# A change to a kernel

A Trainium2 kernel in Tile. Each change is traced through the code before it is run; then its result is given, and at the end why.

## The inputs

From the reference program:

~~~python
D_MODEL = 1024
BATCH = 1
SEQ = 2048
DEPTH = 1
CHUNK = 64
QBLOCK = 128
HEAD_DIM = 64
MIX_WIDTH = D_MODEL
A_HEADS = 4
A_WIDTH = A_HEADS * 2 * HEAD_DIM
B_HEADS = 8
B_WIDTH = B_HEADS * HEAD_DIM
IN_WIDTH = 6 * 512
D_FF = ((8 * D_MODEL // 3 + 255) // 256) * 256
PLE_DIM = 256
ROPE_THETA = 10000.0
LN_EPS = 1e-5
DEEPNORM_ALPHA = (2.0 * DEPTH) ** 0.25
DEEPNORM_BETA = (8.0 * DEPTH) ** -0.25
kernel_name = "hymba_diff_stickbreak_deepnorm_encoder"
_first_inputs = setup_inputs
_narrow_inputs = setup_inputs
~~~

The reference program's inputs, by name, type and shape:

~~~text
x: float32 [1, 2048, 1024]
p: float32 [1, 1, 2048, 256]
ln_emb_g: float32 [1024]
ln_emb_b: float32 [1024]
w_in: float32 [1, 1024, 3072]
lam_q1: float32 [1, 64]
lam_k1: float32 [1, 64]
lam_q2: float32 [1, 64]
lam_k2: float32 [1, 64]
subln_g: float32 [1, 128]
w_out: float32 [1, 1024, 1024]
ln1_g: float32 [1, 1024]
ln1_b: float32 [1, 1024]
w_ffn_gate: float32 [1, 1024, 2816]
w_ffn_up: float32 [1, 1024, 2816]
w_ffn_down: float32 [1, 2816, 1024]
ln2_g: float32 [1, 1024]
ln2_b: float32 [1, 1024]
w_ple_gate: float32 [1, 1024, 1024]
b_ple_gate: float32 [1, 1024]
w_ple_proj: float32 [1, 256, 1024]
ln3_g: float32 [1, 1024]
ln3_b: float32 [1, 1024]
~~~

## The kernel

This version passes the check below.

~~~python
import math
from contextlib import ExitStack
import numpy as np
import concourse.bass as bass
import concourse.tile as tile
from concourse import mybir
from concourse.masks import make_identity
F32 = mybir.dt.float32
F32R = mybir.dt.float32r
BF16 = mybir.dt.bfloat16
AF = mybir.ActivationFunctionType
ALU = mybir.AluOpType
AX = mybir.AxisListType
PSUM = bass.MemoryType.PSUM
DRAM = bass.MemoryType.DRAM
S = 2048
D = 1024
KT = D // 128
FF = 2816
NF = FF // 128
PLE = 256
TG = 512
NTG = S // TG
EPS = 1e-5
ALPHA = 2.0 ** 0.25
NEG = -1e30
LAM_INIT = 0.8 - 0.6 * math.exp(-0.3 * 0)
RS = 2.0 ** -11
def trunk(tc, ctx, a, out):
    nc = tc.nc
    vec, act, pe, pool, sync = nc.vector, nc.scalar, nc.tensor, nc.gpsimd, nc.sync
    def f(t):
        return t.bitcast(F32)
    const = ctx.enter_context(tc.tile_pool(name="const", bufs=1))
    dram = ctx.enter_context(tc.tile_pool(name="scratch", bufs=1, space=DRAM))
    h0_d = dram.tile([S, D], F32, name="h0_d")
    qA_d = dram.tile([8, 2, 64, S], F32, name="qA_d")
    kA_d = dram.tile([8, 2, 64, S], F32, name="kA_d")
    qB_d = dram.tile([8, 2, 64, S], F32, name="qB_d")
    kB_d = dram.tile([8, 2, 64, S], F32, name="kB_d")
    vA_d = dram.tile([S, 4, 2, 128], F32, name="vA_d")
    vB_d = dram.tile([S, 8, 2, 64], F32, name="vB_d")
    mix_d = dram.tile([KT, 128, S], F32, name="mix_d")
    hT_d = dram.tile([NTG, KT, 128, 2, TG], F32, name="hT_d")
    ident = const.tile([128, 128], F32, name="ident")
    make_identity(nc, ident)
    identb = const.tile([128, 128], BF16, name="identb")
    vec.tensor_copy(identb, ident)
    maskA = const.tile([128, 64], BF16, name="maskA")
    pool.memset(maskA, 0.0)
    pool.memset(maskA[0:64], NEG)
    maskB = const.tile([128, 128], BF16, name="maskB")
    pool.memset(maskB, 0.0)
    pool.affine_select(out=maskB, in_=maskB, pattern=[[-1, 128]], base=-1, channel_multiplier=1,
                       compare_op=ALU.is_ge, fill=NEG)
    mhalf = const.tile([128, 4], F32, name="mhalf")
    pool.memset(mhalf, -0.5)
    epst = const.tile([128, 1], F32, name="epst")
    pool.memset(epst, EPS)
    ones = const.tile([128, 128], F32, name="ones")
    pool.memset(ones, 1.0)
    neglam = const.tile([128, 1], F32, name="neglam")
    gs2 = const.tile([128, 1], F32, name="gs2")
    with tc.tile_pool(name="lamp", bufs=1) as lp:
        lam = lp.tile([128, 4, 64], F32, name="lam")
        for j, n in enumerate(("lam_q1", "lam_k1", "lam_q2", "lam_k2")):
            sync.dma_start(out=lam[:, j], in_=a[n].to_broadcast([128, 64]))
        pr = lp.tile([128, 2, 64], F32, name="pr")
        vec.tensor_tensor(out=pr, in0=lam[:, 0:4:2], in1=lam[:, 1:4:2], op=ALU.mult)
        sm = lp.tile([128, 2], F32, name="sm")
        vec.tensor_reduce(out=sm, in_=pr, axis=AX.X, op=ALU.add)
        ee = lp.tile([128, 2], F32, name="ee")
        act.activation(out=ee, in_=sm, func=AF.Exp)
        vec.tensor_tensor(out=neglam, in0=ee[:, 1:2], in1=ee[:, 0:1], op=ALU.subtract)
        vec.tensor_scalar(out=neglam, in0=neglam, scalar1=-LAM_INIT, scalar2=None, op0=ALU.add)
        gcol = lp.tile([128, 1], F32, name="gcol")
        sync.dma_start(out=gcol, in_=a["subln_g"])
        vec.tensor_scalar(out=gs2, in0=gcol, scalar1=(1.0 - LAM_INIT) * RS, scalar2=None, op0=ALU.mult)
    def mm3(ps, lh, ll, rh, rl, first, last):
        pe.matmul(ps, lh, rh, start=first, stop=False)
        pe.matmul(ps, lh, rl, start=False, stop=False)
        pe.matmul(ps, ll, rh, start=False, stop=last)
    def split(src, hi, lo, lo_eng=None, scale=None, early=0):
        if early:
            with tc.high_priority(early):
                return split(src, hi, lo, lo_eng, scale)
        if scale is None:
            act.activation(out=hi, in_=src, func=AF.Copy)
            (lo_eng or vec).tensor_tensor(out=lo, in0=src, in1=f(hi), op=ALU.subtract)
        else:
            act.activation(out=hi, in_=src, func=AF.Copy, scale=scale)
            (lo_eng or vec).scalar_tensor_tensor(out=lo, in0=src, scalar=scale, in1=f(hi),
                                                 op0=ALU.mult, op1=ALU.subtract)
    def load_gb(gp, *names):
        res = []
        for name in names:
            hs = []
            for i in range(2):
                t = gp.tile([128, 512], F32, name="gb", tag="gb")
                sync.dma_start(out=t, in_=a[name][:, 512 * i:512 * i + 512].to_broadcast([128, 512]))
                hs.append(t)
            res.append(hs)
        return res
    def layer_norm(sp, src, dst, g, b):
        st = sp.tile([128, 2, 6], F32, name="st", tag="st")
        for j in range(2):
            vec.bn_stats(out=st[:, j], in_=src[:, 512 * j:512 * j + 512])
        mv = sp.tile([128, 2], F32, name="mv", tag="mv")
        vec.bn_aggr(out=mv, in_=st)
        rstd = sp.tile([128, 2], F32, name="rstd", tag="rstd")
        pool.tensor_tensor(out=rstd[:, 1:2], in0=mv[:, 1:2], in1=epst, op=ALU.add)
        pool.tensor_tensor(out=rstd[:, 0:1], in0=rstd[:, 1:2], in1=mhalf[:, 0:1], op=ALU.pow)
        hs = [slice(0, 512), slice(512, 1024)]
        for j in range(2):
            vec.scalar_tensor_tensor(out=src[:, hs[j]], in0=src[:, hs[j]], scalar=mv[:, 0:1], in1=g[j],
                                     op0=ALU.subtract, op1=ALU.mult)
        for j in range(2):
            vec.scalar_tensor_tensor(out=dst[:, hs[j]], in0=src[:, hs[j]], scalar=rstd[:, 0:1], in1=b[j],
                                     op0=ALU.mult, op1=ALU.add)
    def to_T(tp, tag, hp, src_tiles, res):
        for k in range(KT):
            ps = tp.tile([128, TG], F32, name="ps", tag=tag)
            for j in range(4):
                pe.transpose(ps[:, 128 * j:128 * j + 128], src_tiles[j][:, 128 * k:128 * k + 128], ident)
            t = hp.tile([128, 2, TG], F32R, name="hT", tag="hT")
            split(ps, t[:, 0], t[:, 1])
            res.append(t)
            yield 0.44
    def load_w(wp, src, tag="w", bufs=None):
        n = src.shape[-1]
        raw = wp.tile([128, n], F32, name="raw", tag="raw", bufs=3)
        sync.dma_start(out=raw, in_=src)
        w = wp.tile([128, 2, n], F32R, name="w", tag=tag, bufs=bufs)
        split(raw, w[:, 0], w[:, 1], lo_eng=pool)
        return w
    def drain(g):
        for _ in g:
            pass
    def merge(*streams):
        drain(merged(*streams))
    def merged(*streams):
        st = [[x[0], float(x[1]), 0.0, x[2] if len(x) > 2 else 0.0] for x in streams]
        while st:
            s = min(st, key=lambda s: s[3] + (1 - s[3]) * s[2] / s[1])
            try:
                cost = next(s[0])
                s[2] += cost
                yield cost
            except StopIteration:
                st.remove(s)
    def advance(g, cost):
        for c in g:
            cost -= c
            if cost <= 0:
                break
    def w_cols(wp, w0, n, tag="w"):
        return [load_w(wp, a["w_in"][128 * k:128 * k + 128, w0:w0 + n], tag) for k in range(KT)]
    def project(c, hT, tg, wp, op, pp, js=None, ws=None):
        c0 = tg * TG
        if c in (0, 1):
            cs = op.tile([128, 2, TG], F32, name="cs", tag="cs", bufs=1)
            sync.dma_start(out=cs[:, 0], in_=a["cos"][:, c0:c0 + TG])
            sync.dma_start(out=cs[:, 1], in_=a["sin"][:, c0:c0 + TG])
            dst = qA_d if c == 0 else kA_d
            for j in js:
                ws = ws or w_cols(wp, 512 * c + 256 * j, 256)
                ps = []
                for hf in range(2):
                    p_ = pp.tile([128, TG], F32, name="pj", tag="pj")
                    m0 = 128 * hf
                    for k in range(KT):
                        mm3(p_, ws[k][:, 0, m0:m0 + 128], ws[k][:, 1, m0:m0 + 128],
                            hT[k][:, 0], hT[k][:, 1], k == 0, k == KT - 1)
                        yield 0.65
                    ps.append(p_)
                t = [op.tile([128, 2, TG], F32, name=f"rt{i}", tag="hl") for i in range(2)]
                for i in range(2):
                    vec.tensor_tensor(out=t[i][:, 0], in0=ps[i], in1=cs[:, i], op=ALU.mult)
                    vec.tensor_tensor(out=t[1 - i][:, 1], in0=ps[i], in1=cs[:, 1 - i], op=ALU.mult)
                pool.tensor_tensor(out=t[0][:, 0], in0=t[0][:, 0], in1=t[1][:, 0], op=ALU.subtract)
                pool.tensor_tensor(out=t[0][:, 1], in0=t[0][:, 1], in1=t[1][:, 1], op=ALU.add)
                for hf in range(2):
                    hl = op.tile([128, 2, TG], F32R, name="hl", tag="hl")
                    split(t[0][:, hf], hl[:, 0], hl[:, 1], scale=0.125 if c == 0 else None)
                    for s in range(2):
                        sync.dma_start(out=dst[4 * j:4 * j + 4, s, 32 * hf:32 * hf + 32, c0:c0 + TG],
                                       in_=f(hl[:, s]))
            return
        ws = ws or w_cols(wp, 512 * c, 512)
        if c in (3, 4):
            dst = qB_d if c == 3 else kB_d
            for m in range(4):
                p_ = pp.tile([128, TG], F32, name="pj", tag="pj")
                for k in range(KT):
                    mm3(p_, ws[k][:, 0, 128 * m:128 * m + 128], ws[k][:, 1, 128 * m:128 * m + 128],
                        hT[k][:, 0], hT[k][:, 1], k == 0, k == KT - 1)
                    yield 0.65
                hl = op.tile([128, 2, TG], F32R, name="hl", tag="hl")
                split(p_, hl[:, 0], hl[:, 1], scale=0.125 if c == 3 else None)
                for s in range(2):
                    sync.dma_start(out=dst[2 * m:2 * m + 2, s, :, c0:c0 + TG], in_=f(hl[:, s]))
        else:
            nh, hd = (4, 128) if c == 2 else (8, 64)
            dst = vA_d if c == 2 else vB_d
            for j in range(4):
                p_ = pp.tile([128, 512], F32, name="pj", tag="pj")
                t0 = 128 * j
                for k in range(KT):
                    mm3(p_, hT[k][:, 0, t0:t0 + 128], hT[k][:, 1, t0:t0 + 128],
                        ws[k][:, 0], ws[k][:, 1], k == 0, k == KT - 1)
                    yield 0.65
                hl = op.tile([128, nh, 2, hd], F32R, name="hl", tag="hl")
                split(p_.rearrange("p (h e) -> p h e", h=nh), hl[:, :, 0], hl[:, :, 1])
                sync.dma_start(out=dst[c0 + t0:c0 + t0 + 128], in_=f(hl))
    def stage_embed():
        with ExitStack() as es:
            pl = lambda n, bufs, **kw: es.enter_context(tc.tile_pool(name=n, bufs=bufs, reuse_waits="tile", **kw))
            hp, xp, sp, gp = pl("p_h", 16), pl("p_x", 2), pl("p_s", 4), pl("p_g", 4)
            wp, op = pl("p_w1", 8), pl("p_o1", 6)
            tp, pp = pl("p_tp", 2, space=PSUM), pl("p_pp", 6, space=PSUM)
            gb = []
            def embed(tg):
                tiles = []
                for j in range(4):
                    r0 = tg * TG + j * 128
                    ht = xp.tile([128, D], F32, name="ht", tag="ht", bufs=6)
                    sync.dma_start(out=ht, in_=a["x"][r0:r0 + 128])
                    if not gb:
                        gb.extend(load_gb(gp, "ln_emb_g", "ln_emb_b"))
                    layer_norm(sp, ht, ht, *gb)
                    sync.dma_start(out=h0_d[r0:r0 + 128], in_=ht)
                    tiles.append(ht)
                return tiles
            wres = {}
            def chunks(tg, hT, cs):
                for c in cs:
                    if c not in wres:
                        wres[c] = w_cols(wp, 512 * c, 512 if c == 2 else 256, f"w{c}")
                    yield from project(c, hT, tg, wp, op, pp, (0,), wres[c])
            def turn(tg, tiles, hT):
                yield from to_T(tp, "tp", hp, tiles, hT)
                for k in range(KT):
                    sync.dma_start(out=hT_d[tg, k], in_=f(hT[k]))
            hT = []
            drain(turn(0, embed(0), hT))
            for tg in range(NTG):
                if tg + 1 < NTG:
                    tiles = embed(tg + 1)
                drain(chunks(tg, hT, (0, 1)))
                nxt = []
                if tg + 1 < NTG:
                    merge((chunks(tg, hT, (2,)), 20.8), (turn(tg + 1, tiles, nxt), 3.5))
                else:
                    drain(chunks(tg, hT, (2,)))
                hT = nxt
    QG = 256
    HP = 200
    def heads_a(need, kp, ep, wp, sp, op, sc, tp, vp):
        pend = tail = nt = None
        for h in range(4):
            yield from need(h)
            kts = [[None] * 4 for _ in range(2)]
            vts = [None] * 4
            for qg in range(S // QG):
                box = []
                cs = 4 * (qg * 2 + 1.5) * 128 * 2 / 2400 + 0.2
                gens = [(scores_a(h, qg, kts, vts, box, kp, ep, sp, sc), cs)]
                if pend is not None:
                    gens.append(pend)
                if tail is not None:
                    gens.append((tail_a(*tail, sp, op, tp), 1.0, 0.1))
                yield from merged(*gens)
                tail = nt
                nt = []
                pend = (sums_a(h, qg, box, nt, wp, op, tp, vp), (qg + 1) * 1.07, 0.25)
        yield from pend[0]
        yield from tail_a(*tail, sp, op, tp)
        yield from tail_a(*nt, sp, op, tp)
    def scores_a(h, qg, kts, vts, box, kp, ep, sp, sc):
        q0 = qg * QG
        kb = q0 // 512
        if q0 % 512 == 0:
            for m in range(2):
                kt = kp.tile([128, 512], F32R, name="kt", tag="kt", bufs=8)
                sync.dma_start(out=f(kt), in_=kA_d[2 * h + m, :, :, 512 * kb:512 * kb + 512]
                               .rearrange("s d t -> (s d) t"))
                kts[m][kb] = kt
            vt = kp.tile([128, 4, 2, 128], F32R, name="vt", tag="vt", bufs=5)
            sync.dma_start(out=f(vt), in_=vA_d[512 * kb:512 * kb + 512, h]
                           .rearrange("(t p) s e -> p t s e", p=128))
            vts[kb] = vt
        qts = []
        for m in range(2):
            qt = kp.tile([128, 2, QG], F32R, name="qt", tag="qt", bufs=4)
            for r in range(2):
                sync.dma_start(out=f(qt[64 * r:64 * r + 64]),
                               in_=qA_d[2 * h + m, :, :, q0:q0 + QG].rearrange("s d t -> d s t"))
            qts.append(qt)
        ws = []
        l0s = sp.tile([128, 2], F32, name="l0s", tag="l0s")
        for t in range(2):
            nk = q0 + 128 * (t + 1)
            es_, ls = [], []
            for m in range(2):
                e = ep.tile([128, S], F32, name=f"e{m}", tag=f"e{m}", bufs=4 if m == 0 else 2)
                parts = [(k0, min(512, nk - k0)) for k0 in range(0, nk, 512)]
                np_ = len(parts)
                mx = sp.tile([128, 4], F32, name="mx", tag="mx")
                for i, (k0, w) in enumerate(parts):
                    ps = sc.tile([128, 512], F32, name="ps", tag="sc")
                    diag = i == np_ - 1
                    ks = kts[m][i][:, :w]
                    pe.matmul(ps[:, :w], qts[m][:, 0, 128 * t:128 * t + 128], ks, start=True, stop=False)
                    pe.matmul(ps[:, :w], qts[m][:, 1, 128 * t:128 * t + 128], ks, start=False, stop=not diag)
                    if diag:
                        pe.matmul(ps[:, w - 64:w], identb, maskA, start=False, stop=True)
                    vec.tensor_scalar(out=e[:, k0:k0 + w], in0=ps[:, :w], scalar1=-1.0,
                                      scalar2=mx[:, i - 1:i] if i else 3.0e38, op0=ALU.mult, op1=ALU.min,
                                      accum_out=mx[:, i:i + 1])
                    yield w * 2 / 2400
                l = sp.tile([128, 3], F32, name="l", tag="l")
                es2 = list(range(0, nk, 1024))
                for i, k0 in enumerate(es2):
                    ks = slice(k0, min(nk, k0 + 1024))
                    act.activation(out=e[:, ks], in_=e[:, ks], func=AF.Exp, scale=-1.0,
                                   bias=mx[:, np_ - 1:np_], accum_out=l[:, i:i + 1])
                if len(es2) > 1:
                    vec.tensor_tensor(out=l[:, 2:3], in0=l[:, 0:1], in1=l[:, 1:2], op=ALU.add)
                    l = l[:, 2:3]
                else:
                    l = l[:, 0:1]
                es_.append(e)
                ls.append(l)
            r = sp.tile([128, 1], F32, name="r", tag="r")
            vec.reciprocal(out=r, in_=ls[1])
            vec.scalar_tensor_tensor(out=r, in0=ls[0], scalar=neglam, in1=r,
                                     op0=ALU.mult, op1=ALU.mult)
            vec.tensor_scalar(out=l0s[:, t:t + 1], in0=ls[0], scalar1=RS, scalar2=None, op0=ALU.mult)
            for k0 in range(0, nk, 1024):
                ks = slice(k0, min(nk, k0 + 1024))
                vec.scalar_tensor_tensor(out=es_[0][:, ks], in0=es_[1][:, ks], scalar=r,
                                          in1=es_[0][:, ks], op0=ALU.mult, op1=ALU.add)
            ws.append(es_[0])
        box.extend((ws, l0s, list(vts)))
    def sums_a(h, qg, box, tail, wp, op, tp, vp):
        q0 = qg * QG
        ws, l0s, vts = box
        av = vp.tile([128, QG], F32, name="av", tag="av")
        last = q0 // 128 + 1
        def turned(i):
            ps = tp.tile([128, 2, QG], F32, name="pt", tag="tp")
            wt = wp.tile([128, 2, 2, QG], F32R, name="wt", tag="wt")
            for u in range(2):
                for j in range(2):
                    if i + u <= q0 // 128 + j:
                        pe.transpose(ps[:, u, 128 * j:128 * j + 128],
                                     ws[j][:, 128 * (i + u):128 * (i + u) + 128], ident)
            if i + 1 < last:
                split(ps, wt[:, 0], wt[:, 1], early=HP)
            else:
                split(ps[:, 0], wt[:, 0, 0], wt[:, 1, 0], early=HP)
                split(ps[:, 1, 128:], wt[:, 0, 1, 128:], wt[:, 1, 1, 128:], early=HP)
            return wt
        wt = turned(0)
        yield 0.45
        for i in range(0, last + 1, 2):
            nx = turned(i + 2) if i + 2 <= last else None
            for u in range(2):
                c0 = 128 if i + u == last else 0
                v = vts[(i + u) // 4]
                mm3(av[:, c0:], v[:, (i + u) % 4, 0], v[:, (i + u) % 4, 1],
                    wt[:, 0, u, c0:], wt[:, 1, u, c0:], i + u == 0, i + u == last)
            wt = nx
            yield 1.07 if i + 2 <= last else 0.64
        y = op.tile([128, QG], F32, name="y", tag="y", bufs=2)
        act.activation(out=y, in_=av, func=AF.Copy)
        sq = op.tile([128, QG], F32, name="sq", tag="sq")
        act.activation(out=sq, in_=av, func=AF.Square, scale=RS)
        tail.extend((h, q0, y, sq, l0s))
    def tail_a(h, q0, y, sq, l0s, sp, op, tp):
        ss = tp.tile([128, 2], F32, name="ss", tag="tp")
        for t in range(2):
            pe.matmul(ss[:, t:t + 1], sq[:, 128 * t:128 * t + 128], ones[:, 0:1], start=True, stop=True)
        le = sp.tile([128, 2], F32, name="le", tag="le")
        vec.scalar_tensor_tensor(out=le, in0=l0s, scalar=EPS, in1=l0s, op0=ALU.mult, op1=ALU.mult)
        den = sp.tile([128, 2], F32, name="den", tag="den")
        vec.scalar_tensor_tensor(out=den, in0=ss, scalar=1.0 / 128.0, in1=le, op0=ALU.mult, op1=ALU.add)
        rst = sp.tile([128, 2], F32, name="rst", tag="rst")
        pool.tensor_tensor(out=rst, in0=den, in1=mhalf[:, 0:2], op=ALU.pow)
        dg = op.tile([128, QG], F32, name="dg", tag="dg")
        for t in range(2):
            vec.tensor_scalar(out=dg[:, 128 * t:128 * t + 128], in0=ident, scalar1=rst[:, t:t + 1],
                              scalar2=None, op0=ALU.mult)
        yield 0.5
        rb = tp.tile([128, QG], F32, name="rb", tag="tp")
        pe.matmul(rb, ones, dg, start=True, stop=True)
        mo = op.tile([128, QG], F32, name="mo", tag="mo")
        vec.scalar_tensor_tensor(out=mo, in0=y, scalar=gs2, in1=rb, op0=ALU.mult, op1=ALU.mult)
        sync.dma_start(out=mix_d[h, :, q0:q0 + QG], in_=mo)
        yield 0.4
    rot = [0]
    def group_b(tg, ep, oms, sp, kp, wp, op, sc, tp, vp):
        q0 = tg * TG
        blocks = [(h, c, sub) for h in range(8) for c in range(tg, -1, -1) for sub in range(2)]
        st = {}
        def scores(blk, u):
            h, c, sub = blk
            if sub == 0 and u == 0:
                if c == tg:
                    qt = kp.tile([128, 2, TG], F32R, name="qt", tag="qt", bufs=2)
                    for r in range(2):
                        sync.dma_start(out=f(qt[64 * r:64 * r + 64]),
                                       in_=qB_d[h, :, :, q0:q0 + TG].rearrange("s d t -> d s t"))
                    cy = sp.tile([128, 4], F32, name="cy", tag="cy") if tg else None
                    st["q"] = qt, cy
                kt = kp.tile([128, 512], F32R, name="kt", tag="kt", bufs=2)
                sync.dma_start(out=f(kt), in_=kB_d[h, :, :, 512 * c:512 * c + 512].rearrange("s d t -> (s d) t"))
                vt = kp.tile([128, 4, 2, 64], F32R, name="vt", tag="vt", bufs=3)
                sync.dma_start(out=f(vt), in_=vB_d[512 * c:512 * c + 512, h].rearrange("(t p) s e -> p t s e", p=128))
                st["k"] = kt, vt
            qt, cy = st["q"]
            kt, vt = st["k"]
            if u == 0:
                st[blk] = [], vt
            t = 2 * sub + u
            diag = c == tg
            w = 128 * (t + 1) if diag else 512
            ps = sc.tile([128, 512], F32, name="ps", tag="sc")
            pe.matmul(ps[:, :w], qt[:, 0, 128 * t:128 * t + 128], kt[:, :w], start=True, stop=False)
            pe.matmul(ps[:, :w], qt[:, 1, 128 * t:128 * t + 128], kt[:, :w], start=False, stop=not diag)
            if diag:
                pe.matmul(ps[:, w - 128:w], identb, maskB, start=False, stop=True)
            om = oms[rot[0] % len(oms)]
            rot[0] += 1
            be = ep.tile([128, 512], F32, name="be", tag="be", bufs=6)
            pr = ep.tile([128, 513], F32, name="pr", tag="pr", bufs=2)
            act.activation(out=om[:, 512 - w:512], in_=ps[:, :w], func=AF.Sigmoid, scale=-1.0)
            act.activation(out=be[:, :w], in_=ps[:, :w], func=AF.Sigmoid)
            rev = om[:, 512:511 - w if w < 512 else None:-1]
            vec.tensor_tensor_scan(out=pr[:, w::-1], data0=rev, data1=rev,
                                   initial=1.0 if diag else cy[:, t:t + 1], op0=ALU.mult, op1=ALU.bypass)
            if c:
                vec.tensor_copy(out=cy[:, t:t + 1], in_=pr[:, 0:1])
            pool.tensor_tensor(out=be[:, :w], in0=be[:, :w], in1=pr[:, 1:w + 1], op=ALU.mult)
            st[blk][0].append(be)
            return w * 2 / 2400
        def turned(blk, p):
            h, c, sub = blk
            ws, vt = st[blk]
            pt = tp.tile([128, 2, 256], F32, name="pt", tag="tp")
            wt = wp.tile([128, 2, 2, 256], F32R, name="wt", tag="wt")
            cut = c == tg and p == sub
            for u in range(2):
                for j in range(u if cut else 0, 2):
                    i = 2 * p + u
                    pe.transpose(pt[:, u, 128 * j:128 * j + 128], ws[j][:, 128 * i:128 * i + 128], ident)
            if cut:
                split(pt[:, 0], wt[:, 0, 0], wt[:, 1, 0])
                split(pt[:, 1, 128:], wt[:, 0, 1, 128:], wt[:, 1, 1, 128:])
            else:
                split(pt, wt[:, 0], wt[:, 1])
            return wt, cut
        def sums(blk, p, wt, cut):
            h, c, sub = blk
            vt = st[blk][1]
            if c == tg and sub == 0 and p == 0:
                st["av"] = vp.tile([128, TG], F32, name="av", tag="av")
            av = st["av"]
            for u in range(2):
                i = 2 * p + u
                c0 = 128 if cut and u else 0
                o = av[:, 256 * sub + c0:256 * sub + 256]
                vs = vt[:, i].rearrange("p s e -> p (s e)")
                pe.matmul(o, vs, wt[:, 0, u, c0:], start=c == tg and sub == 0 and i == 0, stop=False)
                pe.matmul(o, vs, wt[:, 1, u, c0:], start=False, stop=c == 0 and sub == 1 and i == pairs(blk) * 2 - 1)
        def pairs(blk):
            return blk[2] + 1 if blk[1] == tg else 2
        def finish(h):
            av = st["av"]
            y = op.tile([64, TG], F32, name="yb", tag="y")
            act.activation(out=y, in_=av[64:128], func=AF.Copy)
            mo = op.tile([64, TG], F32, name="mob", tag="mo")
            vec.tensor_tensor(out=mo, in0=av[0:64], in1=y, op=ALU.add)
            r0 = 64 * (h % 2)
            sync.dma_start(out=mix_d[4 + h // 2, r0:r0 + 64, q0:q0 + TG], in_=mo)
        steps = [(blk, p) for blk in blocks for p in range(pairs(blk))]
        after = dict(zip(blocks, blocks[1:]))
        yield scores(blocks[0], 0)
        yield scores(blocks[0], 1)
        yield scores(blocks[1], 0)
        wt = turned(*steps[0])
        yield 0.44
        for n, (blk, p) in enumerate(steps):
            first, last = p == 0, p == pairs(blk) - 1
            nb = after.get(blk)
            if first and nb:
                yield scores(nb, 1)
            if last and nb and nb in after:
                yield scores(after[nb], 0)
            nx = turned(*steps[n + 1]) if n + 1 < len(steps) else None
            sums(blk, p, *wt)
            wt = nx
            yield 0.87
            if last and blk[1] == 0 and blk[2] == 1:
                finish(blk[0])
    def cost_b(tg):
        n = 8 * (tg * 4 * 512 + 1280)
        return n * 2 / 2400 + 8 * (tg * 4 + 3) * 0.87
    def dense(b_of):
        with ExitStack() as es:
            pl = lambda n, bufs, **kw: es.enter_context(tc.tile_pool(name=n, bufs=bufs, reuse_waits="tile", **kw))
            fp, w1, gp, sp, op = pl("d_f", 4), pl("d_w1", 4), pl("d_g", 4), pl("d_s", 4), pl("d_o", 2)
            tk, wp, hp = pl("d_t", 8), pl("d_w2", 5), pl("d_h", 12)
            gu, acc = pl("d_gu", 2, space=PSUM), pl("d_acc", 2, space=PSUM)
            def mixT(tg):
                res = []
                for k in range(KT):
                    raw = wp.tile([128, TG], F32, name="mraw", tag="raw", bufs=3)
                    sync.dma_start(out=raw, in_=mix_d[k, :, tg * TG:tg * TG + TG])
                    t = hp.tile([128, 2, TG], F32R, name="mT", tag="hT")
                    split(raw, t[:, 0], t[:, 1])
                    res.append(t)
                return res
            def part(lhs, ws, j):
                ps = acc.tile([128, 512], F32, name="acc", tag="acc")
                n = len(ws)
                for i in range(n):
                    l = lhs[i]
                    mm3(ps, l[:, 0, 128 * j:128 * j + 128], l[:, 1, 128 * j:128 * j + 128],
                        ws[i][:, 0], ws[i][:, 1], i == 0, i == n - 1)
                    yield 0.65
                return ps
            def w_tiles(name, ks, fh):
                return [load_w(wp, a[name][128 * k:128 * k + 128, 512 * fh:512 * fh + 512]) for k in ks]
            def add_to(s, ps, first):
                if first:
                    vec.scalar_tensor_tensor(out=s, in0=s, scalar=ALPHA, in1=ps, op0=ALU.mult, op1=ALU.add)
                else:
                    vec.tensor_tensor(out=s, in0=s, in1=ps, op=ALU.add)
            def out_proj(tg, ht, mT):
                load_h0(tg, ht)
                for p in range(2):
                    yield from out_part(p, ht, mT)
                drain(norm(ht, "ln1"))
            def load_h0(tg, ht):
                for j in range(4):
                    t = tk.tile([128, D], F32, name="tok", tag="tok")
                    r0 = tg * TG + 128 * j
                    sync.dma_start(out=t, in_=h0_d[r0:r0 + 128])
                    ht.append(t)
            def out_both(ht, mT):
                for p in range(2):
                    yield from out_part(p, ht, mT)
            def out_part(p, ht, mT):
                ks = range(4 * p, 4 * p + 4)
                for fh in range(2):
                    ws = w_tiles("w_out", ks, fh)
                    for j in range(4):
                        ps = yield from part([mT[k] for k in ks], ws, j)
                        add_to(ht[j][:, 512 * fh:512 * fh + 512], ps, p == 0)
            def norm(ht, name):
                g, b = load_gb(gp, name + "_g", name + "_b")
                for j in range(4):
                    layer_norm(sp, ht[j], ht[j], g, b)
                    yield 1.0
            def normed_T(ht, name, hT):
                yield from norm(ht, name)
                yield 2.0
                yield from to_T(acc, "acc", hp, ht, hT)
            def gate_up(m, hT):
                pss = []
                for name in ("w_ffn_gate", "w_ffn_up"):
                    ps = gu.tile([128, TG], F32, name="gu", tag="gu")
                    for kh in range(2):
                        raw = w1.tile([128, 4, 128], F32, name="w1r", tag="w1r", bufs=2)
                        sync.dma_start(out=raw, in_=a[name][m, :, 4 * kh:4 * kh + 4])
                        w = w1.tile([128, 2, 4, 128], F32R, name="w1", tag="w1")
                        split(raw, w[:, 0], w[:, 1], lo_eng=pool)
                        for k in range(4):
                            kk = 4 * kh + k
                            mm3(ps, w[:, 0, k], w[:, 1, k], hT[kk][:, 0], hT[kk][:, 1], kk == 0, kk == KT - 1)
                            yield 0.65
                    pss.append(ps)
                sg = op.tile([128, TG], F32, name="sg", tag="sg")
                act.activation(out=sg, in_=pss[0], func=AF.Sigmoid)
                vec.tensor_tensor(out=sg, in0=sg, in1=pss[0], op=ALU.mult)
                vec.tensor_tensor(out=sg, in0=sg, in1=pss[1], op=ALU.mult)
                ft = fp.tile([128, 2, TG], F32R, name="ft", tag="ft")
                split(sg, ft[:, 0], ft[:, 1])
                return ft
            PF = 3
            parts = [list(range(m, min(m + PF, NF))) for m in range(0, NF, PF)]
            def ffn(h1, hT, fts, p0, p1):
                for p, ms in list(enumerate(parts))[p0:p1]:
                    for m in ms + [ms[-1] + 1]:
                        if m < NF and m not in fts:
                            fts[m] = yield from gate_up(m, hT)
                    for fh in range(2):
                        ws = w_tiles("w_ffn_down", ms, fh)
                        for j in range(4):
                            ps = yield from part([fts[m] for m in ms], ws, j)
                            add_to(h1[j][:, 512 * fh:512 * fh + 512], ps, p == 0)
            def embedded(tg, use):
                pT = []
                for k in range(2):
                    raw = wp.tile([128, TG], F32, name="praw", tag="raw", bufs=3)
                    sync.dma_start(out=raw, in_=a["pT"][128 * k:128 * k + 128, tg * TG:tg * TG + TG])
                    t = hp.tile([128, 2, TG], F32R, name="pT", tag="hT")
                    split(raw, t[:, 0], t[:, 1])
                    pT.append(t)
                for fh in range(2):
                    ws = w_tiles("w_ple_proj", range(2), fh)
                    for j in range(4):
                        ps = yield from part(pT, ws, j)
                        use(j, slice(512 * fh, 512 * fh + 512), ps)
            def ple(tg, h2, hT, es_=None):
                bg, = load_gb(gp, "b_ple_gate")
                gts = [fp.tile([128, D], F32, name="gt", tag="ft") for _ in range(4)]
                def gated(j, fs, e):
                    vec.tensor_tensor(out=gts[j][:, fs], in0=gts[j][:, fs], in1=e, op=ALU.mult)
                    add_to(h2[j][:, fs], gts[j][:, fs], True)
                for p in range(2):
                    ks = range(4 * p, 4 * p + 4)
                    for fh in range(2):
                        fs = slice(512 * fh, 512 * fh + 512)
                        ws = w_tiles("w_ple_gate", ks, fh)
                        for j in range(4):
                            ps = yield from part([hT[k] for k in ks], ws, j)
                            vec.tensor_tensor(out=gts[j][:, fs], in0=gts[j][:, fs] if p else bg[fh], in1=ps,
                                              op=ALU.add)
                            if p:
                                act.activation(out=gts[j][:, fs], in_=gts[j][:, fs], func=AF.Sigmoid)
                                if es_:
                                    gated(j, fs, es_[j][:, fs])
                if not es_:
                    yield from embedded(tg, gated)
                drain(norm(h2, "ln3"))
                for j in range(4):
                    r0 = tg * TG + 128 * j
                    sync.dma_start(out=out[r0:r0 + 128], in_=h2[j])
            h1, hT = [], []
            drain(out_proj(0, h1, mixT(0)))
            drain(to_T(acc, "acc", hp, h1, hT))
            for tg in range(1, NTG):
                drain(b_of(tg))
            for tg in range(NTG):
                more = tg + 1 < NTG
                drain(ffn(h1, hT, {}, 0, len(parts)))
                h2, h1, h2T, hT = h1, [], [], []
                if more:
                    mT = mixT(tg + 1)
                    load_h0(tg + 1, h1)
                    merge((out_both(h1, mT), 41.6), (normed_T(h2, "ln2", h2T), 9.5))
                    merge((ple(tg, h2, h2T), 52.0), (normed_T(h1, "ln1", hT), 9.5))
                else:
                    es_ = [tk.tile([128, D], F32, name="e", tag="tok") for _ in range(4)]
                    def keep(j, fs, ps):
                        act.activation(out=es_[j][:, fs], in_=ps, func=AF.Copy)
                    drain(norm(h2, "ln2"))
                    drain(embedded(tg, keep))
                    drain(to_T(acc, "acc", hp, h2, h2T))
                    drain(ple(tg, h2, h2T, es_))
    with ExitStack() as pes:
        stage_embed()
        wp = pes.enter_context(tc.tile_pool(name="p_w", bufs=9, reuse_waits="tile"))
        op = pes.enter_context(tc.tile_pool(name="p_o", bufs=5, reuse_waits="tile"))
        hp = pes.enter_context(tc.tile_pool(name="q_h", bufs=8, reuse_waits="tile"))
        def filler(tg, cs, pp):
            hT = []
            for k in range(KT):
                t = hp.tile([128, 2, TG], F32R, name="hTq", tag="hT")
                sync.dma_start(out=f(t), in_=hT_d[tg, k])
                hT.append(t)
            for c in cs:
                yield from project(c, hT, tg, wp, op, pp, (1,))
        with ExitStack() as es:
            pl = lambda n, bufs, **kw: es.enter_context(tc.tile_pool(name=n, bufs=bufs, reuse_waits="tile", **kw))
            kp, ep, ap_, sp, aop = pl("a_k", 2), pl("a_e", 1), pl("a_w", 2), pl("a_s", 6), pl("a_o", 1)
            pp = pl("a_pp", 2, space=PSUM)
            sc, tp, vp = pl("a_sc", 3, space=PSUM), pl("a_tp", 2, space=PSUM), pl("a_vp", 1, space=PSUM)
            left = [0]
            def fill():
                for tg in range(4):
                    yield from filler(tg, (0, 1), pp)
                left[0] = 1
                for tg in range(3):
                    yield from filler(tg, (3, 4, 5), pp)
            fg = fill()
            def need(h):
                if h == 2:
                    while not left[0]:
                        yield next(fg)
            with tc.manual_schedule(engines={mybir.EngineType.PE}):
                merge((heads_a(need, kp, ep, ap_, sp, aop, sc, tp, vp), 8 * 17408 * 2 / 2400 + 4 * 36 * 1.07 + 32),
                      (fg, 83.2 + 3 * 62.4))
        bes = ExitStack()
        pl = lambda n, bufs, **kw: bes.enter_context(
            tc.tile_pool(name=n, bufs=bufs, reuse_waits="tile", side="right", **kw))
        kp, ep, ap_, sp, aop, cp = pl("b_k", 2), pl("b_e", 1), pl("b_w", 2), pl("b_s", 3), pl("b_o", 1), pl("b_c", 1)
        oms = []
        for i in range(2):
            om = cp.tile([128, 513], F32, name=f"om{i}")
            pool.memset(om[:, 512:513], 1.0)
            oms.append(om)
        def b_of(tg):
            return group_b(tg, ep, oms, sp, kp, ap_, aop, sc, tp, vp)
        with ExitStack() as es:
            pl0 = lambda n, bufs: es.enter_context(tc.tile_pool(name=n, bufs=bufs, space=PSUM, reuse_waits="tile"))
            sc, tp, vp, pp = pl0("b0_sc", 3), pl0("b0_tp", 2), pl0("b0_vp", 1), pl0("b_pp", 2)
            drain(b_of(0))
            drain(filler(3, (3, 4, 5), pp))
        sc, tp, vp = pl("b_sc", 2, space=PSUM), pl("b_tp", 1, space=PSUM), pl("b_vp", 1, space=PSUM)
    dense(b_of)
    bes.close()
_ORDER = ["x", "pT", "ln_emb_g", "ln_emb_b", "w_in", "cos", "sin", "lam_q1", "lam_k1", "lam_q2", "lam_k2",
          "subln_g", "w_out", "ln1_g", "ln1_b", "w_ffn_gate", "w_ffn_up", "w_ffn_down", "ln2_g", "ln2_b",
          "w_ple_gate", "b_ple_gate", "w_ple_proj", "ln3_g", "ln3_b"]
def layout(inputs):
    i = {k: np.asarray(v) for k, v in inputs.items()}
    o = {"x": i["x"][0], "pT": i["p"][0, 0].T}
    for n in ("ln_emb_g", "ln_emb_b"):
        o[n] = i[n].reshape(1, D)
    for n in ("lam_q1", "lam_k1", "lam_q2", "lam_k2", "ln1_g", "ln1_b", "ln2_g", "ln2_b", "b_ple_gate",
              "ln3_g", "ln3_b"):
        o[n] = i[n]
    o["subln_g"] = i["subln_g"].reshape(128, 1)
    w = i["w_in"][0]
    parts = []
    for c in range(6):
        p = w[:, 512 * c:512 * c + 512]
        if c < 2:
            p = p.reshape(D, 2, 4, 2, 32).transpose(0, 1, 3, 2, 4).reshape(D, 512)
        parts.append(p)
    o["w_in"] = np.concatenate(parts, axis=1)
    inv = (np.float32(1) / (10000.0 ** (np.arange(0, 64, 2) / 64)).astype(np.float32)).astype(np.float32)
    ang = inv[:, None] * np.arange(S, dtype=np.float32)[None, :]
    o["cos"] = np.tile(np.cos(ang), (4, 1))
    o["sin"] = np.tile(np.sin(ang), (4, 1))
    for n in ("w_out", "w_ffn_down", "w_ple_gate", "w_ple_proj"):
        o[n] = i[n][0]
    for n in ("w_ffn_gate", "w_ffn_up"):
        o[n] = i[n][0].reshape(KT, 128, NF, 128).transpose(2, 1, 0, 3)
    return {k: np.ascontiguousarray(o[k]) for k in _ORDER}
def kernel(**inputs):
    import concourse.bacc as bacc
    from concourse.bass_utils import run_bass_kernel_spmd
    nc = bacc.Bacc("TRN2", target_bir_lowering=False, num_devices=1)
    lay = layout(inputs)
    arrays, aps = {}, {}
    for name, v in lay.items():
        arrays[f"in_{name}_dram"] = v
        aps[name] = nc.dram_tensor(f"in_{name}_dram", v.shape, mybir.dt.from_np(v.dtype), kind="ExternalInput").ap()
    out = nc.dram_tensor("out_0_dram", (S, D), F32, kind="ExternalOutput").ap()
    with tile.TileContext(nc, schedule_with_timeline_sim=True) as tc, ExitStack() as ctx:
        trunk(tc, ctx, aps, out)
    r = run_bass_kernel_spmd(nc, [arrays], core_ids=[0])
    return r.results[0]["out_0_dram"].reshape(1, S, D)
~~~

## The check

Each version is built for the chip and then run in the instruction-level simulator with its race detector on. The run must end, and the outputs must be finite and agree with the reference within bounds. A version can fail by a data race, a semaphore race, a deadlock, NaN or inf, wrong values, a read of memory that it has not written, or a refusal by the build. The simulator fills memory that was never written with NaN and refuses most reads of bytes that still belong to an earlier tile. Tile gives a tile its slot at its first write; tiles of one tag take their slots in the order in which the code first writes them, while other ready work may be reordered; a deadlock over slots is found when the kernel is built. The race detector takes semaphore waits and drains, with what follows from them, as order. Queue order serves between TensorE's matmuls and transposes, except in the row-tile case below; on another engine it does not order a compute instruction's write after an earlier compute instruction's read, whatever the distance. It also counts as data races, when nothing orders them, two engines on one PSUM bank and 32-partition quadrant, reads included; two matmuls from different row tiles of one tiling mode into one bank and quadrant; and two Pool instructions in which different Q7 cores both read or both write the same 16 partitions, the cores being counted from each operand's start partition. A wait on an engine's compute instruction covers its earlier compute instructions. Most reads of SBUF or PSUM bytes last written under another tensor's name are refused, padding included.

## Change 1, to the kernel above

~~~diff
--- before.py
+++ after.py
@@ -268,7 +268,7 @@
                 if pend is not None:
                     gens.append(pend)
                 if tail is not None:
-                    gens.append((tail_a(*tail, sp, op, tp), 1.0, 0.1))
+                    gens.append((tail_a(*tail, sp, op, tp), 1.0, 0.05))
                 yield from merged(*gens)
                 tail = nt
                 nt = []
@@ -349,7 +349,7 @@
         last = q0 // 128 + 1
         def turned(i):
             ps = tp.tile([128, 2, QG], F32, name="pt", tag="tp")
-            wt = wp.tile([128, 2, 2, QG], F32R, name="wt", tag="wt")
+            wt = wp.tile([128, 2, 2, QG], F32R, name="wt", tag="wt", bufs=3)
             for u in range(2):
                 for j in range(2):
                     if i + u <= q0 // 128 + j:
@@ -361,42 +361,45 @@
                 split(ps[:, 0], wt[:, 0, 0], wt[:, 1, 0], early=HP)
                 split(ps[:, 1, 128:], wt[:, 0, 1, 128:], wt[:, 1, 1, 128:], early=HP)
             return wt
-        wt = turned(0)
-        yield 0.45
+        wts = [turned(0)]
+        yield 0.43
+        if last > 1:
+            wts.append(turned(2))
+            yield 0.43
         for i in range(0, last + 1, 2):
-            nx = turned(i + 2) if i + 2 <= last else None
+            if i + 4 <= last:
+                wts.append(turned(i + 4))
+            wt = wts.pop(0)
             for u in range(2):
                 c0 = 128 if i + u == last else 0
                 v = vts[(i + u) // 4]
                 mm3(av[:, c0:], v[:, (i + u) % 4, 0], v[:, (i + u) % 4, 1],
                     wt[:, 0, u, c0:], wt[:, 1, u, c0:], i + u == 0, i + u == last)
-            wt = nx
-            yield 1.07 if i + 2 <= last else 0.64
+            yield 1.07 if i + 4 <= last else 0.64
         y = op.tile([128, QG], F32, name="y", tag="y", bufs=2)
         act.activation(out=y, in_=av, func=AF.Copy)
-        sq = op.tile([128, QG], F32, name="sq", tag="sq")
+        sq = op.tile([128, QG], F32, name="sq", tag="sq", bufs=1)
         act.activation(out=sq, in_=av, func=AF.Square, scale=RS)
         tail.extend((h, q0, y, sq, l0s))
     def tail_a(h, q0, y, sq, l0s, sp, op, tp):
         ss = tp.tile([128, 2], F32, name="ss", tag="tp")
         for t in range(2):
             pe.matmul(ss[:, t:t + 1], sq[:, 128 * t:128 * t + 128], ones[:, 0:1], start=True, stop=True)
-        le = sp.tile([128, 2], F32, name="le", tag="le")
+        le = sp.tile([128, 2], F32, name="le", tag="le", bufs=2)
         vec.scalar_tensor_tensor(out=le, in0=l0s, scalar=EPS, in1=l0s, op0=ALU.mult, op1=ALU.mult)
-        den = sp.tile([128, 2], F32, name="den", tag="den")
+        den = sp.tile([128, 2], F32, name="den", tag="den", bufs=2)
         vec.scalar_tensor_tensor(out=den, in0=ss, scalar=1.0 / 128.0, in1=le, op0=ALU.mult, op1=ALU.add)
-        rst = sp.tile([128, 2], F32, name="rst", tag="rst")
+        rst = sp.tile([128, 2], F32, name="rst", tag="rst", bufs=2)
         pool.tensor_tensor(out=rst, in0=den, in1=mhalf[:, 0:2], op=ALU.pow)
-        dg = op.tile([128, QG], F32, name="dg", tag="dg")
+        dg = op.tile([128, QG], F32, name="dg", tag="sq", bufs=1)
         for t in range(2):
             vec.tensor_scalar(out=dg[:, 128 * t:128 * t + 128], in0=ident, scalar1=rst[:, t:t + 1],
                               scalar2=None, op0=ALU.mult)
         yield 0.5
         rb = tp.tile([128, QG], F32, name="rb", tag="tp")
         pe.matmul(rb, ones, dg, start=True, stop=True)
-        mo = op.tile([128, QG], F32, name="mo", tag="mo")
-        vec.scalar_tensor_tensor(out=mo, in0=y, scalar=gs2, in1=rb, op0=ALU.mult, op1=ALU.mult)
-        sync.dma_start(out=mix_d[h, :, q0:q0 + QG], in_=mo)
+        vec.scalar_tensor_tensor(out=y, in0=y, scalar=gs2, in1=rb, op0=ALU.mult, op1=ALU.mult)
+        sync.dma_start(out=mix_d[h, :, q0:q0 + QG], in_=y)
         yield 0.4
     rot = [0]
     def group_b(tg, ep, oms, sp, kp, wp, op, sc, tp, vp):
@@ -675,7 +678,9 @@
                 yield from project(c, hT, tg, wp, op, pp, (1,))
         with ExitStack() as es:
             pl = lambda n, bufs, **kw: es.enter_context(tc.tile_pool(name=n, bufs=bufs, reuse_waits="tile", **kw))
-            kp, ep, ap_, sp, aop = pl("a_k", 2), pl("a_e", 1), pl("a_w", 2), pl("a_s", 6), pl("a_o", 1)
+            kp, ep, sp = pl("a_k", 2), pl("a_e", 1), pl("a_s", 6)
+            ap_ = sp
+            aop = sp
             pp = pl("a_pp", 2, space=PSUM)
             sc, tp, vp = pl("a_sc", 3, space=PSUM), pl("a_tp", 2, space=PSUM), pl("a_vp", 1, space=PSUM)
             left = [0]
@@ -690,7 +695,7 @@
                 if h == 2:
                     while not left[0]:
                         yield next(fg)
-            with tc.manual_schedule(engines={mybir.EngineType.PE}):
+            if 1:
                 merge((heads_a(need, kp, ep, ap_, sp, aop, sc, tp, vp), 8 * 17408 * 2 / 2400 + 4 * 36 * 1.07 + 32),
                       (fg, 83.2 + 3 * 62.4))
         bes = ExitStack()
~~~

### Trace

1. The diff in order.
 - Merge key: the `tail_a` start offset goes from 0.1 to 0.05.
 - `wt`: tag "wt" gets `bufs=3`.
 - `sums_a`: a list `wts` holds up to two turned tiles, and a third is turned before each consume.
 - `sq`: `bufs=1` is now explicit.
 - `le`, `den`, `rst`: `bufs=2` in `sp`.
 - `dg`: moves from its own tag to `tag="sq", bufs=1`.
 - `mo`: removed; the product goes into `y` in place, and the DMA reads `y`.
 - Pools `a_w` and `a_o` go; `ap_` and `aop` become `sp` (`a_s`, default 6).
 - `with tc.manual_schedule(engines={PE})` becomes `if 1:`.

2. Merge offset. `merged` picks the least of `s[3] + (1 - s[3]) * s[2] / s[1]`. Scores start at 0, the tail at 0.05, sums at 0.25. Scores run until they pass 0.05, then the tail's first part is traced (`ss`, `le`, `den`, `rst`, `dg`), giving it key 0.05 + 0.95*0.5 = 0.525. Sums begin only when scores have passed 0.25. So inside the main loop the tail's first part always precedes any step of that turn's sums.

3. `wt` depth, qg=0: last=1, so `wts=[turned(0)]`, no second tile, one trip, yields 0.43 + 0.64 = 1.07. qg=1: last=3, tiles 0 and 2 are turned first; trip i=0 tests 4<=3, false, and pops 0; i=2 pops 2. qg=7: last=15, tiles 0 and 2; i=0 turns 4 and pops 0 (three live); i=10 turns 14; i=12 tests 16<=15 and pops 12; i=14 pops 14. Three slots hold three live tiles, and turned(i+6) follows the matmuls that free tile i. Tile 14 is the diagonal one, and it takes the `else` split as before; its `c0` of 128 skips the unwritten half. This part holds.

4. Can the `tp` ring stall on that? Each `pt` is released by its split, which needs only a `wt` slot, and that slot's previous readers are matmuls already traced. No cycle there.

5. Space, in bytes per partition, since the sum is near the limit. const 1792; `p_w` raw 3*2048 and w 9*4096 = 43008; `p_o` cs 4096 and hl 20480 = 24576; `q_h` 32768; `a_k` 16384 + 20480 + 8192 = 45056; `a_e` 32768 + 16384 = 49152. `a_s`: four small tags at 6*32 = 768, three at 2*32 = 192, wt 12288, y 2048, sq 1024 = 16320. The total is 212672. The Trainium skill's SBUF page gives about 208 KiB, 212992, after the descriptor scratch. It fits, with only a small margin left.

6. Is `y` in place legal? `vec.scalar_tensor_tensor(out=y, in0=y, scalar=gs2, in1=rb, ...)` has one PSUM tensor, `rb`, and SBUF inputs otherwise; the PSUM page allows one PSUM tensor input. The accesses keep the same indices, and Tile's dependencies order the DMA after the write. With two slots, y(n+2) waits for the DMA of y(n), which belongs to a tail traced earlier. Fine.

7. Removal of manual scheduling: PE work may now be reordered by Tile, but matmuls into one `av` share a tile, and its write dependencies keep them in order. `ss` columns each use `start=True` in one bank; the second clears bits and leaves the first column's data. No value changes here.

8. Shared tag "sq", one slot, main loop. With index n for the n-th (h, qg), n = 0..31, turn k traces scores(k), sums(k-1), tail(k-2). Turn 2: tail(0) traces the `ss` matmuls reading sq0, then dg0; its second part (rb0 reads dg0) has key 0.525, while sums(1) reaches its `sq` line only on the resume after its whole cost, key about 1. The order is sq0, ss0, dg0, rb0, sq1. Each slot holder is finished before the next is traced. Turn 31 (h=3, qg=7) likewise: tail(29) gives dg29 and rb29, then sums(30) gives sq30. The ring is sound in the loop.

9. Does the epilogue keep that order? After turn 31, `tail = nt` is the list of sums(30), and `pend` is sums(31). Then:
 `yield from pend[0]`
 `yield from tail_a(*tail, sp, op, tp)`
 `yield from tail_a(*nt, sp, op, tp)`
Here sums(31) runs to its end first, so sq31 is traced before tail(30) begins. First writes in tag "sq" come in the order sq30, sq31, dg30, dg31, with one slot.

10. Following the slot. sq31 waits for sq30's release, whose reader is ss30. ss30 is traced later, but needs only sq30 and a `tp` slot, freed by the `pt` splits of sums(31), so it can run. Then sq31 takes the slot. dg30 waits for sq31's release, which needs its readers, `pe.matmul(ss[:, t:t + 1], sq[...], ones...)` of tail(31).

11. Can ss31 go ahead of dg30? Tag "tp" order is ss30, rb30, ss31, rb31. Tiles of one tag are first written in code order, so ss31 may not be first written before rb30. `pe.matmul(rb, ones, dg, start=True, stop=True)` for rb30 reads dg30. So dg30 waits for sq31's release, that for ss31, that for rb30, and that for dg30. The second `tp` slot does not help, since the order of first writes blocks, not the count. Nor does reordering on PE help: the edges come from data and tag order. In the earlier version `dg` had its own tag, so dg30 never waited on sq31.

12. The remaining streams cannot break it: the filler writes "pj", "hl", "w" and "hT", none of which holds or frees the "sq" slot or a "tp" tile. `le`, `den` and `rst` with two slots release within their own tail.

13. Weighing. Space, `wt` depth and in-place `y` close by the lines cited. The epilogue's order sq31 before dg30 in a one-slot tag closes a cycle with the "tp" order on every schedule, and slot deadlocks are found at build. The forecast is a deadlock.

Verdict before the run: it deadlocks (chance of passing: 7 in 100).

### Result

The version deadlocked.

~~~text
DeadlockException: Deadlock detected!
Tile dg_9685 (needed by I-9686, InstTensorScalarPtr from kernel.py::396) is waiting for a slot of tag 'sq' of pool 'a_s' (bufs=1); all of that tag's slots are held by sq_9674.
Tile w_10682 (needed by I-10683, InstActivation from kernel.py::88) is waiting for a slot of tag 'w' (without tag= or offset=, a tile's tag is its name) of pool 'p_w' (bufs=9); all of that tag's slots are held by w_10517, w_10522, w_10527, w_10532, w_10537, w_10542, w_10547, w_10552, w_10677.
Tile raw_10695 (needed by I-10696, InstDMACopy from kernel.py::132) is waiting for a slot of tag 'raw' (without tag= or offset=, a tile's tag is its name) of pool 'p_w' (bufs=3); all of that tag's slots are held by raw_10680, raw_10685, raw_10690.
If the tiles on a line above must be live at the same time, raise bufs= for their tag or give some of them another tag.
  line 759, in kernel: with tile.TileContext(nc, schedule_with_timeline_sim=True) as tc, ExitStack() as ctx:
~~~

## Trying a fix

Steps 9 to 11 found this fault. `dg_9685`, written by `I-9686`, is dg30; the one slot of tag 'sq' is held by `sq_9674`, sq31, traced immediately before tail(30). The 'w' and 'raw' waits are likely consequences. The repair must trace tail(30) before sums(31), as the loop does.

~~~diff
--- before.py
+++ after.py
@@ -274,6 +274,6 @@
                 nt = []
                 pend = (sums_a(h, qg, box, nt, wp, op, tp, vp), (qg + 1) * 1.07, 0.25)
+        yield from tail_a(*tail, sp, op, tp)
         yield from pend[0]
-        yield from tail_a(*tail, sp, op, tp)
         yield from tail_a(*nt, sp, op, tp)
     def scores_a(h, qg, kts, vts, box, kp, ep, sp, sc):
~~~

The first writes of tag "sq" become sq30, dg30, sq31, dg31, and each holder's last reader is traced before the next holder. The list of sums(30) is filled in turn 31, so tail(30) has its operands. No tile is added, so the 212672 bytes stay. A fault hidden behind the deadlock remains possible, since the version without manual PE scheduling has not yet been simulated, but the data dependencies appear complete. A pass is likely. Chance of passing: 88 in 100.

The patched version passed the check.

The run confirms that tracing tail(30) first removes the deadlock; this version was not run on a chip. The patch cures the fault for the check. "The repair must trace tail(30) before sums(31), as the loop does" is too strong: the loop interleaves the two, and it suffices that rb30 is traced before sq31. Nothing is given up: change 1 did not interleave the two in the epilogue either, and the patch only swaps their order there. No other place needs mending.

## Why change 1 failed

The rule is in the check text: a tile gets its slot at its first write, and tiles of one tag are first written in code order. In a one-slot tag, each reader that must free the slot therefore has to run without a later tile of that tag. Before the change `dg` had its own tag, so the epilogue's order of sums before tail did no harm.

On a chip. The build stops while the instructions are being ordered, so no program exists and nothing reaches a chip.

The trace in hindsight. Steps 8 to 11 decided it. Recounted, the sums' yields total 1.07 * (qg + 1), so key 1 in step 8 holds, and the 212672 bytes of step 5 hold, just below about 212,800.

Step 12 is false in its list: 'the filler writes "pj", "hl", "w" and "hT"'. It also writes "raw" through `load_w` and "cs" for `c in (0, 1)`. None of these uses the "sq" slot or tag "tp", so the conclusion stands. Step 1 is false where it says that a third tile is turned "before each consume": the test `i + 4 <= last` turns none before the last two consumes, as step 3 has it.

The patched version, with the same `wt` depth, in-place `y`, pool sizes and unscheduled PE work, passed, which settles those doubts for the check.

To carry over. When two tiles that used to have separate tags are put into one tag, write out the order of first writes in the code after the loop as well as inside it. Then check that every holder's last reader can run without the tile that waits for its slot, including through the order of other shared tags.
